# Decoder with differential attention, gated delta rule, MLA, FFN and experts

A Trainium2 kernel in raw Bass, and a series of changes to it. Each change is traced through the code, then its result is given.

Each engine runs one long program under `block_`, and hand-placed semaphores order the engines against each other. Matmul results go through four slots of `ps`. `Ring.plan` numbers every stage's fills, the tensor engine raises `ps_full[s]` after a fill, and the reading engine raises `ps_free[s]` after its read; `take`, `full` and `done` turn the ring's numbers into waits. Weights stream from HBM through `WS` = 5 slots of `wring`. The Vector and Scalar engines do norms, gates and softmax steps, GpSimd builds broadcasts and masked blocks for the delta rule and issues cache and state DMAs, and semaphores such as `lam_ready`, `c_ready`, `e_out` and `mx_ready` order the buffers that do not pass through `ps`.

## The inputs

The reference program's inputs, by name, type and shape:

~~~text
x_prompt: float32 [1, 128, 1024]
x_sample: float32 [1, 512, 1024]
state_delta: float32 [1, 1, 2, 4, 128, 128]
cache_diff_k: float32 [1, 1, 4, 128, 128]
cache_diff_v: float32 [1, 1, 4, 128, 128]
cache_mla_ckv: float32 [1, 1, 128, 256]
cache_mla_krope: float32 [1, 1, 128, 64]
c: float32 [1, 1024]
c_ctx: float32 [1024]
mod_w: float32 [2, 1024, 6144]
mod_b: float32 [2, 6144]
norm_mix: float32 [2, 1024]
norm_ffn: float32 [2, 1024]
final_norm: float32 [1024]
ev_w_in: float32 [1, 1024, 3600]
ev_conv_w: float32 [1, 3, 1536]
ev_a_log: float32 [1, 2, 4]
ev_dt_bias: float32 [1, 2, 4]
ev_onorm: float32 [1, 128]
ev_lambda: float32 [1, 4, 64]
ev_subln: float32 [1, 128]
ev_w_out: float32 [1, 1024, 1024]
ffn_w_gu: float32 [1, 1024, 5632]
ffn_w_down: float32 [1, 2816, 1024]
od_w_in: float32 [1, 1024, 704]
od_q_norm: float32 [1, 384]
od_kv_norm: float32 [1, 256]
od_w_uq: float32 [1, 384, 1536]
od_w_ukv: float32 [1, 256, 2048]
od_w_out: float32 [1, 1024, 1024]
moe_router: float32 [1, 1024, 8]
moe_w_gu: float32 [1, 8, 1024, 2816]
moe_w_down: float32 [1, 8, 1408, 1024]
~~~

## The kernel

This version passes the check below. Parts that the changes do not touch are left out, as marked.

~~~python
from contextlib import ExitStack
import numpy as np
import concourse.bass as bass
from concourse import mybir
ALU = mybir.AluOpType
ACT = mybir.ActivationFunctionType
AX = mybir.AxisListType
F32 = mybir.dt.float32
U32 = mybir.dt.uint32
P = 128
D = 1024
KD = D // P
SEQ, DEC_SEQ, PAST = 128, 512, 128
T = SEQ + DEC_SEQ
NT = T // P
HT = T // 2
TK = T + PAST
SEGS = ((0, SEQ, 0), (SEQ, T, 1))
H = 4
HC = 8
ROPE = 64
FC = 2816 // P
NE = 8
EC = 1408 // P
WS = 5
WB = 2048
LEVELS = 7
NEG = -30000.0
EPS = 1e-6
LAM_INIT = 0.8 - 0.6
LK = 11
C_ID, C_ONE, C_TRI, C_NEG, C_LVL, C_ROT = 0, 128, 256, 512, 768, 768 + LEVELS * 256
C_IOTA = C_ROT + 128
C_EPS = C_IOTA + 8
C_COLS = C_EPS + 1
S_NORM, S_MODB, S_CONV = 0, 40, 136
S_ONORM, S_SUBLN, S_QN, S_KVN, S_DTB, S_ALOG, S_C = 172, 173, 174, 177, 179, 187, 195
S_COLS = S_C + 16
class Ring:
    def __init__(self, slots):
        self.slots, self.used, self.stages = slots, [0] * slots, {}
    def plan(self, stage, each, turns=1):
        per = [(each - s + self.slots - 1) // self.slots for s in range(self.slots)]
        self.stages[stage] = (list(self.used), per, each, turns)
        self.used = [u + turns * p for u, p in zip(self.used, per)]
    def use(self, stage, j, turn=0):
        before, per, _, _ = self.stages[stage]
        s = j % self.slots
        return s, turn * per[s] + before[s] + j // self.slots
class Steps:
    def __init__(self, eng, sem):
        self.eng, self.sem, self.n, self.off = eng, sem, 0, 0
    def did(self, ins):
        ins.then_inc(self.sem, 1)
        self.n += 1
    def sync(self):
        self.eng.wait_ge(self.sem, self.n + self.off)
    def then(self, ins):
        self.did(ins)
        self.sync()
    def loop(self, turn, each):
        self.start, self.off = self.n, turn * each
    def end(self, each, turns):
        assert self.n - self.start == each, (self.n - self.start, each)
        self.n, self.off = self.start + each * turns, 0
def spread(ap, axis, n):
    v = ap.unsqueeze(axis)
    shape = list(v.shape)
    shape[axis] = n
    return v.broadcast_to(shape)
def attention_items(heads):
    return [(h, t) for h in range(heads) for t in range(NT)]
# ... lines 73 to 83 left out
def program(nc, I, O):
    with ExitStack() as ctx:
        def sb(name, shape, dt=F32):
            return ctx.enter_context(nc.sbuf_tensor(name, shape, dt))
        def sem(name):
            return ctx.enter_context(nc.semaphore(name))
# ... lines 90 to 106 left out
        dsm = sb("dsm", [P, 7, 2, NT, H])
        att = sb("att", [P, 16])
        osd = sb("osd", [P, NT * H])
        ps = ctx.enter_context(nc.psum_tensor("ps", [P, 4, 1024], F32))
        def pair(slot, n=HT):
            return ps[:, slot, :].rearrange("p (b n) -> p b n", b=2)[:, :, 0:n]
        ident, ones = cst[:, C_ID:C_ID + P], cst[:, C_ONE:C_ONE + P]
        tri = [cst[:, C_TRI + d * P:C_TRI + (d + 1) * P] for d in range(2)]
        rot = cst[:, C_ROT:C_ROT + P]
        iota8 = cst[:, C_IOTA:C_IOTA + 8]
        eps = cst[:, C_EPS:C_EPS + 1]
        cos, sin = cossin[:, 0, :], cossin[:, 1, :]
        def chunks(base, n, width):
            return arena[:, base:base + n * width].rearrange("p (n w) -> p n w", n=n)
        xc = xT[:, :].rearrange("p (k t) -> p k t", k=KD)
        tc = tmp[:, :].rearrange("p (k t) -> p k t", k=KD)
        qkvT, zT = chunks(0, 12, T), chunks(7680, 4, T)
        qT, kT, vB = chunks(10240, H, T), chunks(12800, H, TK), chunks(15872, NT + 1, 512)
# ... lines 125 to 129 left out
        oS = chunks(5120, NT, 512)
        dE, dM, dC, dD, dT1 = (tmp[:, i * 1024:(i + 1) * 1024] for i in range(5))
        Sst = [hT[:, :, :].rearrange("p k t -> p (k t)")[:, i * 1024:(i + 1) * 1024] for i in range(2)]
        actT = chunks(0, FC, T)
        yacc = chunks(11 * T, NT, D)
        sg = tmp[:, 0:2 * T].rearrange("p (b t) -> p b t", b=2)
        qn, qr, kn, vC = chunks(0, HC, T), chunks(5120, 4, T), chunks(7680, HC, TK), chunks(13824, NT + 1, 1024)
        krT, ckv, cq = arena[:, 19968:19968 + TK], chunks(20736, 2, TK), chunks(22272, 3, T)
        krraw = arena[:, 24192:24192 + T]
        pC = tmp[:, 0:2 * T].rearrange("p (b t) -> p b t", b=2)
        aC = tmp[:, 2 * T:4 * T].rearrange("p (b t) -> p b t", b=2)
        qraw = tmp[:, 4 * T:6 * T].rearrange("p (b t) -> p b t", b=2)
        g_, beta, gcum, glast, eg, ed, el = (dsm[:, i, :, :, :] for i in range(7))
        w_full = [sem(f"w_full{s}") for s in range(WS)]
        ps_full = [sem(f"ps_full{s}") for s in range(4)]
        ps_free = [sem(f"ps_free{s}") for s in range(4)]
        act_step, dve_step, pool_step = sem("act_step"), sem("dve_step"), sem("pool_step")
        consts_in, x_in, caches_in, mla_caches_in, state_in = (
            sem(n) for n in ("consts_in", "x_in", "caches_in", "mla_caches_in", "state_in"))
        csilu_ready, lam_ready, lam_exp, modA_ready = (
            sem(n) for n in ("csilu_ready", "lam_ready", "lam_exp", "modA_ready"))
        sq_ready, std_ready, hs_ready, h_ready = (sem(n) for n in ("sq_ready", "std_ready", "hs_ready", "h_ready"))
        conv_ready, qkv_ready, cn_sq, cn_out = (sem(n) for n in ("conv_ready", "qkv_ready", "cn_sq", "cn_out"))
        gate_in, gate_e, gate_l, g_ready = (sem(n) for n in ("gate_in", "gate_e", "gate_l", "g_ready"))
        decay_in, decay_out = sem("decay_in"), sem("decay_out")
        mx_ready, a_ready = sem("mx_ready"), sem("a_ready")
        gb_ready, e_in, e_out, c_ready, dt_ready = (
            sem(n) for n in ("gb_ready", "e_in", "e_out", "c_ready", "dt_ready"))
        s_zero, r_ready, vd_ready = sem("s_zero"), sem("r_ready"), sem("vd_ready")
        os_ready, od_ready, on_ready = sem("os_ready"), sem("od_ready"), sem("on_ready")
        top_ready, top_exp, yacc_zero = sem("top_ready"), sem("top_exp"), sem("yacc_zero")
        kv_out, state_out, mla_out, y_out = (sem(n) for n in ("kv_out", "state_out", "mla_out", "y_out"))
        R = Ring(4)
        plan_b, plan_c = attention_plan(H, 2), attention_plan(HC, 1)
        rope_order = [("P", 0)] + [x for c in range(1, 8) for x in (("P", c), ("R", c - 1))] + [("R", 7)]
        uq_order = [("P", 0)] + [x for c in range(1, 4) for x in (("P", c), ("R", c - 1))] + [("R", 3)]
        DL = 4 + 3 * (LEVELS - 1) - 1
        SCAN = [(0, 0), (1, 4), (2, 3), (3, 2), (4, 1)]
        for stage, each, turns in (
                ("lam", 1, 1), ("mod", 2, 12), ("norm0", 1, 1), ("qkv", 12, 1), ("z", 4, 1), ("gat", 1, 1),
                ("qk", 16, 1), ("vb", NT, 1), ("l2", 8, 1), ("att0", len(plan_b), 1), ("obn", H, 1),
                ("cum", 1, 1), ("tri", DL * NT, 1), ("scan", 5 * NT, 1), ("onrm", NT, 1), ("eo", 4, 2),
                ("norm1", 1, 1), ("fgu", 2 * EC, 2), ("fdn", 2, 4),
                ("norm2", 1, 1), ("oi", 7, 1), ("mlan", 2, 1), ("uqn", HC, 1), ("uqr", 8, 1), ("kn", HC, 1),
                ("vv", NT + 1, 1), ("att1", len(plan_c), 1), ("oo", 4, 2),
                ("norm3", 1, 1), ("rt", 1, 1), ("moe", 2 * EC + 6, NE), ("yt", KD, 1), ("norm4", 1, 1)):
            R.plan(stage, each, turns)
        def take(stage, j, turn=0):
            s, n = R.use(stage, j, turn)
            if not (isinstance(n, int) and n == 0):
                nc.tensor.wait_ge(ps_free[s], n)
            return s
        def full(eng, stage, j, turn=0):
            s, n = R.use(stage, j, turn)
            eng.wait_ge(ps_full[s], n + 1)
            return s
        def done(eng, stage, j, turn=0):
            s, n = R.use(stage, j, turn)
            eng.wait_ge(ps_free[s], n + 1)
        W = Ring(WS)
        loads = {
            "mod": (I["w_mod"], WB, 4, 12, lambda j: ("mod", 0)),
            "qkv": (I["w_ev"][0:6], WB, 6, 1, lambda j: ("qkv", 2 * j + 1)),
            "z": (I["w_ev"][6:8], WB, 2, 1, lambda j: ("z", 2 * j + 1)),
            "gat": (I["w_evg"], KD * 16, 1, 1, lambda j: ("gat", 0)),
            "qk": (I["w_ev"][8:12], WB, 4, 1, lambda j: ("qk", rope_order.index(("P", 2 * j + 1)))),
            "vb": (I["w_ev"][12:14], WB, 2, 1, lambda j: ("vb", NT - 1)),
# ... lines 197 to 214 left out
        def block(stage, j, turn=0):
            s, n = W.use(stage, j, turn)
            nc.tensor.wait_ge(w_full[s], 16 * (n + 1))
            return wring[:, s, :]
# ... lines 219 to 240 left out
        def load_stage(sync, stage):
# ... lines 242 to 251 left out
            for j in range(ahead, each):
                load(sync, stage, j, turns - 1)
        def mm(out, lhsT, rhs, first, last):
            return nc.tensor.matmul(out, lhsT, rhs, start=first, stop=last)
        def pe_linear(stage, j, turn, weights, source, n=HT):
            s = take(stage, j, turn)
            out = pair(s, n)
            nk = len(weights)
            for half in range(2):
                for k in range(nk):
                    last = mm(out[:, half, :], weights[k], source(k, half * n, half * n + n), k == 0, k == nk - 1)
            last.then_inc(ps_full[s], 1)
            return s
        def from_h(k, a, b):
            return hT[:, k, a:b]
        def cols(w, nk, width, c):
            return [w[:, k * width + c * P:k * width + (c + 1) * P] for k in range(nk)]
        def pe_lam():
            nc.tensor.wait_ge(consts_in, 16 * 4)
            nc.tensor.wait_ge(lam_ready, 1)
            s = take("lam", 0)
            mm(ps[:, s, 0:2], cst[0:64, C_ONE:C_ONE + P], lam_pr[:, :], True, True).then_inc(ps_full[s], 1)
        def pe_mod():
            nc.tensor.wait_ge(csilu_ready, 1)
            with nc.tensor.Fori(0, 12) as i:
                s = take("mod", 0, i)
                for b in range(4):
                    w = block("mod", b, i)
                    for kk in range(2):
                        k = 2 * b + kk
                        for half in range(2):
                            last = mm(ps[0:2, s, half * 512:(half + 1) * 512], csilu[:, 2 * k:2 * k + 2],
                                      w[:, kk * D + half * 512:kk * D + (half + 1) * 512], k == 0, k == KD - 1)
                last.then_inc(ps_full[s], 1)
                done(nc.tensor, "mod", 0, i)
                s = take("mod", 1, i)
                for j in range(KD):
                    last = mm(ps[:, s, 2 * j:2 * j + 2], tmp[0:2, j * P:(j + 1) * P], ident[0:2, 0:2], True, True)
                last.then_inc(ps_full[s], 1)
        def dve_mod(dve):
            with dve.Fori(0, 12) as i:
                s = full(dve, "mod", 0, i)
                nc.vector.tensor_copy(tmp[0:2, 0:D], ps[0:2, s, :]).then_inc(ps_free[s], 1)
                s = full(dve, "mod", 1, i)
                nc.vector.tensor_tensor(
                    modcol[:, bass.ds(i * 16, 16)].rearrange("p (k c) -> p k c", c=2),
                    ps[:, s, 0:16].rearrange("p (k c) -> p k c", c=2),
                    spread(wsm[:, bass.ds(i * 8 + S_MODB, 8)], 2, 2), ALU.add).then_inc(ps_free[s], 1)
            done(dve, "mod", 1, 11)
            for n, m in enumerate((1, 4, 7, 10)):
                last = nc.vector.scalar_tensor_tensor(
                    modA[:, n, :, :], modcol[:, m * 16:m * 16 + 16].rearrange("p (k c) -> p k c", c=2), 1.0,
                    spread(wsm[:, S_NORM + n * 8:S_NORM + n * 8 + 8], 2, 2), ALU.add, ALU.mult)
            last.then_inc(modA_ready, 1)
        def act_norm(act, n, x_done):
            x_done(act)
            for k in range(KD):
                nc.scalar.activation(tc[:, k, :], xc[:, k, :], ACT.Square).then_inc(sq_ready, 1)
            s = full(act, f"norm{n}", 0)
            nc.scalar.activation(std[:, :].rearrange("p (b n) -> p b n", b=2), pair(s), ACT.Sqrt,
                                 bias=eps, scale=1.0 / D).then_inc(ps_free[s], 1)
            if n < 4:
                m = (0, 3, 6, 9)[n]
                if n == 0:
                    act.wait_ge(modA_ready, 1)
                for k in range(KD):
                    act.wait_ge(hs_ready, 8 * n + k + 1)
                    for a, b, c in SEGS:
                        last = nc.scalar.activation(hT[:, k, a:b], hT[:, k, a:b], ACT.Identity,
                                                    bias=modcol[:, m * 16 + 2 * k + c:m * 16 + 2 * k + c + 1])
                    last.then_inc(h_ready, 1)
        def pe_norm(n):
            s = take(f"norm{n}", 0)
            for k in range(KD):
                nc.tensor.wait_ge(sq_ready, 8 * n + k + 1)
                for half in range(2):
                    last = nc.tensor.matmul(pair(s)[:, half, :], ones, tc[:, k, half * HT:(half + 1) * HT],
                                            start=(k == 0), stop=(k == KD - 1))
            last.then_inc(ps_full[s], 1)
        def dve_norm(dve, st, n):
# ... lines 332 to 335 left out
            for k in range(KD):
                for a, b, c in (SEGS if n < 4 else ((0, T, 0),)):
                    A = modA[:, n, k, c:c + 1] if n < 4 else wsm[:, S_NORM + 32 + k:S_NORM + 33 + k]
# ... lines 339 to 377 left out
        def pe_even_in():
# ... lines 379 to 393 left out
            for j, (what, c) in enumerate(rope_order):
# ... lines 395 to 398 left out
                else:
                    done(nc.tensor, "qk", rope_order.index(("P", c)))
                    s = take("qk", j)
                    mm(ps[:, s, 0:DEC_SEQ], rot, qkraw[:, c % 2, SEQ:T], True, True).then_inc(ps_full[s], 1)
            w = [block("vb", 0), block("vb", 1)]
            for t in range(NT):
# ... lines 405 to 410 left out
        def act_even_in(act):
            for c in range(12):
                s = full(act, "qkv", c)
                nc.scalar.activation(raw[:, 1:1 + SEQ], ps[:, s, 0:SEQ], ACT.Copy)
                nc.scalar.activation(raw[:, 2 + SEQ:2 + HT], ps[:, s, SEQ:HT], ACT.Copy)
                nc.scalar.activation(raw[:, 2 + HT:2 + T], ps[:, s, 512:512 + HT], ACT.Copy).then_inc(ps_free[s], 1)
                act.wait_ge(conv_ready, c + 1)
                nc.scalar.activation(qkvT[:, c, 0:SEQ], cv[:, 0:SEQ], ACT.Silu)
                nc.scalar.activation(qkvT[:, c, SEQ:T], cv[:, SEQ + 1:T + 1], ACT.Silu).then_inc(qkv_ready, 1)
            for c in range(4):
                s = full(act, "z", c)
                nc.scalar.activation(zT[:, c, :].rearrange("p (b n) -> p b n", b=2), pair(s), ACT.Silu
                                     ).then_inc(ps_free[s], 1)
            act.wait_ge(gate_in, 1)
            gr = gates_sb[:, :].rearrange("p (t c) -> p t c", c=16)
            nc.scalar.activation(gr[:, :, 8:16], gr[:, :, 8:16], ACT.Exp, scale=-1.0)
            nc.scalar.activation(dsm[:, 2, :, :, :].rearrange("p a t h -> p (a t h)"),
                                 dsm[:, 2, :, :, :].rearrange("p a t h -> p (a t h)"), ACT.Exp, scale=-1.0)
            nc.scalar.activation(wsm[:, S_ALOG:S_ALOG + 8], wsm[:, S_ALOG:S_ALOG + 8], ACT.Exp).then_inc(gate_e, 1)
            act.wait_ge(gate_e, 1)
            nc.scalar.activation(dsm[:, 2, :, :, :].rearrange("p a t h -> p (a t h)"),
                                 dsm[:, 2, :, :, :].rearrange("p a t h -> p (a t h)"), ACT.Ln,
                                 bias=ones[:, 0:1]).then_inc(gate_l, 1)
            for c in range(8):
                j = rope_order.index(("P", c))
                if c >= 2:
                    done(act, "qk", rope_order.index(("R", c - 2)))
                s = full(act, "qk", j)
                nc.scalar.activation(qkraw[:, c % 2, :].rearrange("p (b n) -> p b n", b=2), pair(s), ACT.Copy,
                                     scale=64 ** -0.5 if c < H else 1.0).then_inc(ps_free[s], 1)
        def dve_rope(st, raw_in, dst, s, prompt=True):
            nc.vector.tensor_copy(dst[:, 0:SEQ], raw_in[:, 0:SEQ])
            nc.vector.tensor_tensor(dst[:, SEQ:T], raw_in[:, SEQ:T], cos, ALU.mult)
            st.then(nc.vector.tensor_tensor(rtmp, ps[:, s, 0:DEC_SEQ], sin, ALU.mult))
            nc.vector.tensor_tensor(dst[:, SEQ:T], dst[:, SEQ:T], rtmp, ALU.add).then_inc(ps_free[s], 1)
# ... lines 446 to 485 left out
        def attention(heads, streams, stage, order, scores, values, probs, turned, item_base, stat):
# ... lines 487 to 489 left out
            def cells(i):
                return att[:, (i % 2) * 8:(i % 2) * 8 + 8]
# ... lines 492 to 519 left out
            def view(i, ap, s):
                if items[i][1] == 0:
                    return ps[:, s, 0:P], ap[:, 0:P]
                return pair(s), ap.rearrange("p (b n) -> p b n", b=2)
            def dve(eng, st):
                for i in range(len(items) + 2):
                    if i < len(items):
                        h, t = items[i]
                        for st_ in range(streams):
                            s = full(eng, stage, at[("scores", i, st_)])
                            src, _ = view(i, probs(i, st_), s)
                            nc.vector.tensor_reduce(cells(i)[:, st_:st_ + 1], src, AX.X if t == 0 else AX.XY,
                                                    ALU.max, negate=True).then_inc(mx_ready, 1)
                        for st_ in range(streams):
                            done(eng, stage, at[("scores", i, st_)])
# ... lines 535 to 552 left out
            def act(eng):
                for i in range(len(items) + 1):
                    if i < len(items):
                        for st_ in range(streams):
                            eng.wait_ge(mx_ready, (item_base * 2 if streams == 1 else 0) + i * streams + st_ + 1)
                            s, _ = R.use(stage, at[("scores", i, st_)])
                            src, dst = view(i, probs(i, st_), s)
                            nc.scalar.activation(dst, src, ACT.Exp, bias=cells(i)[:, st_:st_ + 1],
                                                 accum_out=cells(i)[:, 2 + st_:3 + st_]).then_inc(ps_free[s], 1)
                    if i >= 1:
# ... lines 563 to 566 left out
        def diff_scores(h, t, st_, a, b):
            r = slice(st_ * ROPE, (st_ + 1) * ROPE)
            return [(qT[r, h, t * P:(t + 1) * P], kT[r, h, a:b])]
        def mla_scores(h, t, st_, a, b):
            r = slice((h % 2) * ROPE, (h % 2 + 1) * ROPE)
            return [(qn[:, h, t * P:(t + 1) * P], kn[:, h, a:b]), (qr[r, h // 2, t * P:(t + 1) * P], krT[r, a:b])]
# ... lines 573 to 576 left out
        def quad(ap):
            return ap.rearrange("p (d h c) -> p d h c", d=2, h=H)
        def per_head(ap):
            return ap.rearrange("p (h c) -> p h c", h=H)
        gb = dT1
        TR = {n: i for i, n in enumerate(["tok", "gram", "grow", "C0"])}
        for lv in range(1, LEVELS):
            for n, what in enumerate(("T1", "XT", "X")):
                TR[(what, lv)] = 4 + 3 * (lv - 1) + n
        def prod(t, what):
            return DL * t + TR[what]
        def pool_delta(pool):
            for t in range(NT):
                if t == 0:
                    pool.wait_ge(g_ready, 1)
                    full(pool, "obn", H - 1)
                    pool.wait_ge(cn_out, 8 + H)
                else:
                    full(pool, "tri", prod(t - 1, ("XT", LEVELS - 1)))
                for d in range(2):
                    last = nc.gpsimd.tensor_copy(quad(gb)[:, d, :, :], spread(g_[:, d, t, :], 2, P))
                last.then_inc(gb_ready, 1)
                done(pool, "tri", prod(t, "gram"))
                for lv in range(LEVELS):
                    if lv == 1:
                        pool.wait_ge(dt_ready, t + 1)
                        full(pool, "tri", prod(t, "C0"))
                    if lv > 1:
                        full(pool, "tri", prod(t, ("T1", lv - 1)))
                    for d in range(2):
                        mask = cst[:, C_LVL + (lv * 2 + d) * P:C_LVL + (lv * 2 + d + 1) * P]
                        last = nc.gpsimd.tensor_tensor(quad(dC)[:, d, :, :], quad(dM)[:, d, :, :],
                                                       spread(mask, 1, H), ALU.mult)
                    last.then_inc(c_ready, 1)
        def pe_delta():
            nc.tensor.wait_ge(g_ready, 1)
            nc.tensor.wait_ge(cn_out, 8)
            s = take("cum", 0)
            for d in range(2):
                mm(ps[:, s, d * 20:d * 20 + 20], tri[d], g_[:, d, :, :].rearrange("p t h -> p (t h)"), True, True)
            mm(ps[:, s, 40:80], ones, g_.rearrange("p d t h -> p (d t h)"), True, True).then_inc(ps_full[s], 1)
            for t in range(NT):
                a, b = t * P, (t + 1) * P
                s = take("tri", prod(t, "tok"))
                for h in range(H):
                    nc.tensor.transpose(ps[:, s, h * P:(h + 1) * P], qkvT[:, H + h, a:b], ident)
                for h in range(H):
                    last = nc.tensor.transpose(ps[:, s, 512 + h * P:512 + (h + 1) * P], qkvT[:, 2 * H + h, a:b], ident)
                last.then_inc(ps_full[s], 1)
                s = take("tri", prod(t, "gram"))
                for h in range(H):
                    mm(ps[:, s, h * P:(h + 1) * P], qkvT[:, H + h, a:b], qkvT[:, H + h, a:b], True, True)
                for h in range(H):
                    last = mm(ps[:, s, 512 + h * P:512 + (h + 1) * P], qkvT[:, H + h, a:b], qkvT[:, h, a:b], True, True)
                last.then_inc(ps_full[s], 1)
                nc.tensor.wait_ge(gb_ready, t + 1)
                s = take("tri", prod(t, "grow"))
                for i in range(2 * H):
                    last = mm(ps[:, s, i * P:(i + 1) * P], gb[:, i * P:(i + 1) * P], tri[i // H], True, True)
                last.then_inc(ps_full[s], 1)
                nc.tensor.wait_ge(c_ready, LEVELS * t + 1)
                s = take("tri", prod(t, "C0"))
                for i in range(2 * H):
                    last = nc.tensor.transpose(ps[:, s, i * P:(i + 1) * P], dC[:, i * P:(i + 1) * P], ident)
                last.then_inc(ps_full[s], 1)
                nc.tensor.wait_ge(dt_ready, t + 1)
                for lv in range(1, LEVELS):
                    nc.tensor.wait_ge(c_ready, LEVELS * t + lv + 1)
                    done(nc.tensor, "tri", prod(t, "C0" if lv == 1 else ("X", lv - 1)))
                    s = take("tri", prod(t, ("T1", lv)))
                    for i in range(2 * H):
                        r = slice(i * P, (i + 1) * P)
                        last = mm(ps[:, s, r], dC[:, r], dD[:, r], True, True)
                    last.then_inc(ps_full[s], 1)
                    done(nc.tensor, "tri", prod(t, ("T1", lv)))
# ... lines 652 to 664 left out
        def act_delta(act):
            act.wait_ge(decay_in, 1)
            flat = [dsm[:, i, :, :, :].rearrange("p d t h -> p (d t h)") for i in range(7)]
            nc.scalar.activation(flat[4], flat[2], ACT.Exp)
            nc.scalar.activation(flat[5], flat[5], ACT.Exp)
            nc.scalar.activation(flat[6], flat[3], ACT.Exp).then_inc(decay_out, 1)
            act.wait_ge(kv_out, 32)
            for t in range(NT):
                s = full(act, "tri", prod(t, "tok"))
                nc.scalar.activation(tok[:, t, :], ps[:, s, :], ACT.Copy).then_inc(ps_free[s], 1)
                act.wait_ge(e_in, t + 1)
                nc.scalar.activation(dE, dE, ACT.Exp).then_inc(e_out, 1)
                for lv in range(1, LEVELS):
                    s = full(act, "tri", prod(t, ("T1", lv)))
                    nc.scalar.activation(dT1, ps[:, s, :], ACT.Copy).then_inc(ps_free[s], 1)
        def dve_delta(dve, st):
# ... lines 681 to 686 left out
            for t in range(NT):
                s = full(dve, "tri", prod(t, "grow"))
                if t == 0:
                    dve.wait_ge(cn_out, 8 + H)
# ... lines 691 to 693 left out
                last.then_inc(ps_free[s], 1)
                done(dve, "tri", prod(t, "grow"))
                for d in range(2):
                    last = nc.vector.scalar_tensor_tensor(
                        quad(dE)[:, d, :, :], quad(dE)[:, d, :, :], 0.0,
                        spread(cst[:, C_NEG + d * P:C_NEG + (d + 1) * P], 1, H), ALU.min, ALU.add)
                last.then_inc(e_in, 1)
                dve.wait_ge(e_out, t + 1)
                s = full(dve, "tri", prod(t, "gram"))
                for d in range(2):
                    nc.vector.tensor_tensor(per_head(Ais[:, t, d * 512:(d + 1) * 512]), per_head(ps[:, s, 512:1024]),
                                            quad(dE)[:, d, :, :], ALU.mult)
                    last = nc.vector.tensor_tensor(quad(dM)[:, d, :, :], quad(dE)[:, d, :, :],
                                                   spread(beta[:, d, t, :], 2, P), ALU.mult)
                st.then(last)
                for d in range(2):
                    last = nc.vector.tensor_tensor(quad(dM)[:, d, :, :], per_head(ps[:, s, 0:512]),
                                                   quad(dM)[:, d, :, :], ALU.mult)
                last.then_inc(ps_free[s], 1)
                done(dve, "tri", prod(t, "gram"))
                dve.wait_ge(c_ready, LEVELS * t + 1)
                nc.vector.tensor_tensor(DTs[:, t, :].rearrange("p (i c) -> p i c", c=P), spread(ident, 1, 2 * H),
                                        dC.rearrange("p (i c) -> p i c", c=P), ALU.subtract).then_inc(dt_ready, 1)
                s = full(dve, "tri", prod(t, "C0"))
                nc.vector.tensor_tensor(dD.rearrange("p (i c) -> p i c", c=P), spread(ident, 1, 2 * H),
                                        ps[:, s, :].rearrange("p (i c) -> p i c", c=P), ALU.subtract
                                        ).then_inc(ps_free[s], 1)
                for lv in range(1, LEVELS):
                    sx = full(dve, "tri", prod(t, ("XT", lv)))
                    if lv < LEVELS - 1:
                        s = full(dve, "tri", prod(t, ("X", lv)))
                        done(dve, "tri", prod(t, "C0" if lv == 1 else ("X", lv - 1)))
                        nc.vector.tensor_tensor(dD, dD, ps[:, s, :], ALU.subtract).then_inc(ps_free[s], 1)
                    if lv == 1:
                        dve.wait_ge(dt_ready, t + 1)
                    else:
                        done(dve, "tri", prod(t, ("XT", lv - 1)))
                    nc.vector.tensor_tensor(DTs[:, t, :], DTs[:, t, :], ps[:, sx, :], ALU.subtract
                                            ).then_inc(ps_free[sx], 1)
        sR, sV, sD, sO = dE, dM, dC, dD
        def pe_scan():
            nc.tensor.wait_ge(s_zero, 1)
            nc.tensor.wait_ge(state_in, 16)
            done(nc.tensor, "tri", prod(NT - 1, ("XT", LEVELS - 1)))
            for i, tiles in enumerate(SCAN):
                S = Sst[min(i, 1)]
                if i > 1:
                    done(nc.tensor, "scan", 5 * (i - 1) + 4)
                for n, base in ((0, H), (1, 0)):
                    s = take("scan", 5 * i + n)
                    for j in range(2 * H):
                        d, h = j // H, j % H
                        t = tiles[d]
                        last = mm(ps[:, s, j * P:(j + 1) * P], qkvT[:, base + h, t * P:(t + 1) * P],
                                  S[:, j * P:(j + 1) * P], True, True)
                    last.then_inc(ps_full[s], 1)
                nc.tensor.wait_ge(r_ready, i + 1)
                s = take("scan", 5 * i + 2)
                for j in range(2 * H):
                    r = slice(j * P, (j + 1) * P)
                    last = mm(ps[:, s, r], DTs[:, tiles[j // H], r], sR[:, r], True, True)
                last.then_inc(ps_full[s], 1)
                done(nc.tensor, "scan", 5 * i + 2)
                s = take("scan", 5 * i + 3)
                for j in range(2 * H):
                    r = slice(j * P, (j + 1) * P)
                    last = mm(ps[:, s, r], Ais[:, tiles[j // H], r], sV[:, r], True, True)
                last.then_inc(ps_full[s], 1)
                nc.tensor.wait_ge(vd_ready, i + 1)
# ... lines 763 to 767 left out
        def dve_scan(dve, st):
            dve.wait_ge(decay_out, 1)
            seen = set()
            for i, tiles in enumerate(SCAN):
                S = Sst[min(i, 1)]
                def scaled(out, inp, factor):
                    for d, t in enumerate(tiles):
                        last = nc.vector.tensor_tensor(quad(out)[:, d, :, :], quad(inp)[:, d, :, :],
                                                       spread(factor[:, d, t, :], 2, P), ALU.mult)
                    return last
# ... lines 778 to 823 left out
        def act_onorm(act):
            act.wait_ge(os_ready, 1)
            nc.scalar.activation(osd[:, :], osd[:, :], ACT.Sqrt, bias=eps, scale=1.0 / P).then_inc(od_ready, 1)
        def pe_onorm():
            nc.tensor.wait_ge(on_ready, 1)
            for t in range(NT):
                s = take("onrm", t)
                for h in range(H):
                    last = nc.tensor.transpose(ps[:, s, h * P:(h + 1) * P], oS[:, t, h * P:(h + 1) * P], ident)
                last.then_inc(ps_full[s], 1)
        def pe_out(stage):
            with nc.tensor.Fori(0, 2) as turn:
                for j in range(4):
                    if j % 2 == 0:
                        w = block(stage, j // 2, turn)
                    pe_linear(stage, j, turn, cols(w, KD, 256, j % 2), from_h)
# ... lines 840 to 871 left out
        def dve_up(dve, stage, j, turn, out):
            done(dve, stage, 2 * j, turn)
            s = full(dve, stage, 2 * j + 1, turn)
            nc.vector.tensor_tensor(out.rearrange("p (b n) -> p b n", b=2),
                                    sg[:, j % 2, :].rearrange("p (b n) -> p b n", b=2), pair(s), ALU.mult
                                    ).then_inc(ps_free[s], 1)
        def pe_odd_in():
            nc.tensor.wait_ge(h_ready, 24)
            for c in range(6):
                if c % 2 == 0:
                    w = block("oi", c // 2)
                pe_linear("oi", c, 0, cols(w, KD, 256, c % 2), from_h)
            pe_colnorm("mlan", mla_groups, 12)
            done(nc.tensor, "oi", 5)
            s = take("oi", 6)
            mm(ps[:, s, 0:DEC_SEQ], rot, krraw[:, SEQ:T], True, True).then_inc(ps_full[s], 1)
        def pe_odd_qkv():
            nc.tensor.wait_ge(cn_out, 13)
            def from_cq(k, a, b):
                return cq[:, k, a:b]
# ... lines 892 to 896 left out
            for j, (what, c) in enumerate(uq_order):
                if what == "P":
                    pe_linear("uqr", j, 0, cols(w, 3, 512, c), from_cq)
                else:
                    done(nc.tensor, "uqr", uq_order.index(("P", c)))
                    s = take("uqr", j)
                    mm(ps[:, s, 0:DEC_SEQ], rot, qraw[:, c % 2, SEQ:T], True, True).then_inc(ps_full[s], 1)
            nc.tensor.wait_ge(cn_out, 14)
            nc.tensor.wait_ge(mla_caches_in, 32)
# ... lines 906 to 1022 left out
        def pe_moe_out():
            done(nc.tensor, "moe", 2 * EC + 5, NE - 1)
            for c in range(KD):
                s = take("yt", c)
                for t in range(NT):
                    last = nc.tensor.transpose(ps[:, s, t * P:(t + 1) * P], yacc[:, t, c * P:(c + 1) * P], ident)
                last.then_inc(ps_full[s], 1)
# ... lines 1030 to 1039 left out
        def _(sync):
            sync.dma_start(wsm[:, :], I["wsm"]).then_inc(consts_in, 16)
            sync.dma_start(cst[:, :], I["cst"]).then_inc(consts_in, 16)
            sync.dma_start(lam_in[:, :], I["lam"]).then_inc(consts_in, 16)
            sync.dma_start(cossin[:, :, :], I["cossin"]).then_inc(consts_in, 16)
            for stage in loads:
                load_stage(sync, stage)
                if stage == "mod":
                    sync.dma_start(xT[:, :], I["x"]).then_inc(x_in, 16)
            sync.wait_ge(hs_ready, 8 * 5)
            sync.dma_start(O["y"], hT[:, :, :].rearrange("p k t -> p (k t)")).then_inc(y_out, 16)
            sync.wait_ge(y_out, 16)
        @block_.gpsimd
        def _(pool):
            pool.dma_start(kT[:, :, T:TK], I["ck"]).then_inc(caches_in, 16)
            pool.dma_start(vB[:, NT, :], I["cv"]).then_inc(caches_in, 16)
            done(pool, "qk", 15)
            pool.dma_start(O["dk"], kT[:, :, 0:SEQ]).then_inc(kv_out, 16)
            done(pool, "vb", 0)
            pool.dma_start(O["dv"], vB[:, 0, :]).then_inc(kv_out, 16)
            full(pool, "vb", NT - 1)
            pool.dma_start(Sst[1], I["state"]).then_inc(state_in, 16)
            pool_delta(pool)
            done(pool, "scan", 4)
            pool.dma_start(O["state"], Sst[0]).then_inc(state_out, 16)
            full(pool, "fdn", 1, 3)
            pool.dma_start(ckv[:, :, T:TK], I["cckv"]).then_inc(mla_caches_in, 16)
            pool.dma_start(krT[:, T:TK], I["ckr"]).then_inc(mla_caches_in, 16)
            done(pool, "oi", 6)
            pool.dma_start(O["kr"], krT[0:ROPE, 0:SEQ]).then_inc(mla_out, 16)
            pool.wait_ge(cn_out, 14)
            pool.dma_start(O["ckv"], ckv[:, :, 0:SEQ]).then_inc(mla_out, 16)
            pool.wait_ge(kv_out, 32)
            pool.wait_ge(state_out, 16)
            pool.wait_ge(mla_out, 32)
        @block_.scalar
        def _(act):
            act.wait_ge(consts_in, 16 * 4)
            nc.scalar.activation(csilu[:, :], wsm[:, S_C:S_C + 16], ACT.Silu).then_inc(csilu_ready, 1)
            s = full(act, "lam", 0)
            nc.scalar.activation(lam_e[:, :], ps[:, s, 0:2], ACT.Exp).then_inc(ps_free[s], 1)
            act_norm(act, 0, lambda a: (a.wait_ge(x_in, 16), full(a, "mod", 1, 11)))
            act_even_in(act)
            act.wait_ge(qkv_ready, 12)
            act_colnorm(act, "l2", l2_groups, 0, [1.0] * 8)
            att0[2](act)
            done(act, "att0", len(plan_b) - 1)
            act.wait_ge(cn_out, 8)
            act_colnorm(act, "obn", obn_groups, 8, [1 / P] * H)
            act_delta(act)
            act_onorm(act)
            act_norm(act, 1, lambda a: done(a, "eo", 3, 1))
            with act.Fori(0, 2) as turn:
                for j in range(EC):
                    act_gate(act, "fgu", j, turn)
            act_norm(act, 2, lambda a: done(a, "fdn", 1, 3))
            act_odd_in(act)
            act_odd_qkv(act)
            att1[2](act)
            act_norm(act, 3, lambda a: done(a, "oo", 3, 1))
            act.wait_ge(top_ready, 1)
            nc.scalar.activation(tw[:, 0, :], tw[:, 0, :], ACT.Exp).then_inc(top_exp, 1)
            with act.Fori(0, NE) as e:
                for j in range(EC):
                    act_gate(act, "moe", j, e)
            act_norm(act, 4, lambda a: done(a, "yt", KD - 1))
        @block_.vector
        def _(dve):
            st = Steps(dve, dve_step)
            dve.wait_ge(consts_in, 16 * 4)
            for i in range(2):
                last = nc.vector.tensor_tensor(lam_pr[:, i:i + 1], lam_in[:, 2 * i:2 * i + 1],
                                               lam_in[:, 2 * i + 1:2 * i + 2], ALU.mult)
            last.then_inc(lam_ready, 1)
            for col in (0, 1 + SEQ, 2 + T):
                last = nc.vector.memset(raw[:, col:col + 1], 0.0)
            st.then(last)
            done(dve, "lam", 0)
            st.then(nc.vector.tensor_tensor(neglam[:, :], lam_e[:, 1:2], lam_e[:, 0:1], ALU.subtract))
            st.then(nc.vector.tensor_scalar(neglam[:, :], neglam[:, :], -LAM_INIT, None, ALU.add))
            st.then(nc.vector.tensor_scalar(wsm[:, S_SUBLN:S_SUBLN + 1], wsm[:, S_SUBLN:S_SUBLN + 1],
                                            1.0 - LAM_INIT, None, ALU.mult))
            dve_mod(dve)
            dve_norm(dve, st, 0)
            dve_even_in(dve, st)
            dve_colnorm(dve, st, "l2", l2_groups)
            dve.wait_ge(caches_in, 32)
            att0[1](dve, st)
            dve_colnorm(dve, st, "obn", obn_groups)
            nc.vector.memset(Sst[0], 0.0).then_inc(s_zero, 1)
            dve_delta(dve, st)
            dve_scan(dve, st)
            dve_residual(dve, "eo", 4, 2, 2)
            dve_norm(dve, st, 1)
            with dve.Fori(0, 2) as turn:
                for j in range(EC):
                    dve_up(dve, "fgu", j, turn, arena[:, bass.ds((turn * EC + j) * T, T)])
            dve_residual(dve, "fdn", 2, 4, 5)
            dve_norm(dve, st, 2)
            dve_odd(dve, st)
            att1[1](dve, st)
            dve_residual(dve, "oo", 4, 2, 8)
            dve_norm(dve, st, 3)
            dve_router(dve, st)
            dve_moe(dve)
            dve_moe_out(dve)
            dve_norm(dve, st, 4)
        @block_.tensor
        def _(pe):
            pe_lam()
            pe_mod()
            pe_norm(0)
            pe_even_in()
            pe_colnorm("l2", l2_groups, 0)
            pe.wait_ge(caches_in, 32)
            att0[0]()
            pe_colnorm("obn", obn_groups, 8)
            pe_delta()
            pe_scan()
            pe_onorm()
            done(pe, "onrm", NT - 1)
            pe.wait_ge(cn_out, 12)
            pe_out("eo")
            pe_norm(1)
            pe_ffn()
            pe_norm(2)
            pe_odd_in()
            pe_odd_qkv()
            done(pe, "vv", NT)
            done(pe, "uqr", 7)
            att1[0]()
            done(pe, "att1", len(plan_c) - 1)
            pe_out("oo")
            pe_norm(3)
            pe_router()
            pe_moe()
            pe_moe_out()
            pe_norm(4)
def kernel(**inputs):
# ... lines 1179 to 1182 left out
    def cut(w, ncols):
        k, n = w.shape
        return w.reshape(k // P, P, n // ncols, ncols).transpose(2, 1, 0, 3).reshape(n // ncols, P, -1)
    def col(w):
        return w.reshape(-1, P).T
    def rows(w):
        return _np.broadcast_to(w.reshape(1, -1), (P, w.size))
    def gate_up(w, nf):
        return w.reshape(KD, P, 2, nf, P).transpose(3, 1, 0, 2, 4).reshape(nf, P, KD * 256)
# ... lines 1192 to 1258 left out
    I = {n[3:]: nc.dram_tensor(n, a.shape, F32, kind="ExternalInput").ap() for n, a in arrays.items()}
    O = {n: nc.dram_tensor(f"out_{n}", s, F32, kind="ExternalOutput").ap() for n, s in outs.items()}
# ... lines 1261 to 1272 left out
~~~

## The check

Each version is built for the chip and then run in the instruction-level simulator with its race detector on. The run must end, and the outputs must be finite and agree with the reference within bounds. A version can fail by a data race (a PSUM bank conflict among them), a semaphore race, a deadlock, NaN or inf, wrong values, a read of memory that it has not written, or a refusal by the build. The simulator fills memory that was never written with NaN and refuses most reads of bytes that still belong to an earlier tile.

## Change 1, to the kernel above

This one passes the check and is taken as given; a later change starts from it.

~~~diff
--- before.py
+++ after.py
@@ -153,8 +153,8 @@
         gate_in, gate_e, gate_l, g_ready = (sem(n) for n in ("gate_in", "gate_e", "gate_l", "g_ready"))
         decay_in, decay_out = sem("decay_in"), sem("decay_out")
         mx_ready, a_ready = sem("mx_ready"), sem("a_ready")
-        gb_ready, e_in, e_out, c_ready, dt_ready = (
-            sem(n) for n in ("gb_ready", "e_in", "e_out", "c_ready", "dt_ready"))
+        gb_ready, e_in, e_out, mt_ready, c_ready, dt_ready = (
+            sem(n) for n in ("gb_ready", "e_in", "e_out", "mt_ready", "c_ready", "dt_ready"))
         s_zero, r_ready, vd_ready = sem("s_zero"), sem("r_ready"), sem("vd_ready")
         os_ready, od_ready, on_ready = sem("os_ready"), sem("od_ready"), sem("on_ready")
         top_ready, top_exp, yacc_zero = sem("top_ready"), sem("top_exp"), sem("yacc_zero")
~~~

## Change 2, to the kernel above

~~~diff
--- before.py
+++ after.py
@@ -166,7 +166,7 @@
         DL = 4 + 3 * (LEVELS - 1) - 1
         SCAN = [(0, 0), (1, 4), (2, 3), (3, 2), (4, 1)]
         for stage, each, turns in (
-                ("lam", 1, 1), ("mod", 2, 12), ("norm0", 1, 1), ("qkv", 12, 1), ("z", 4, 1), ("gat", 1, 1),
+                ("lam", 2, 1), ("mod", 2, 12), ("norm0", 1, 1), ("qkv", 12, 1), ("z", 4, 1), ("gat", 1, 1),
                 ("qk", 16, 1), ("vb", NT, 1), ("l2", 8, 1), ("att0", len(plan_b), 1), ("obn", H, 1),
                 ("cum", 1, 1), ("tri", DL * NT, 1), ("scan", 5 * NT, 1), ("onrm", NT, 1), ("eo", 4, 2),
                 ("norm1", 1, 1), ("fgu", 2 * EC, 2), ("fdn", 2, 4),
@@ -269,8 +269,9 @@
         def pe_lam():
             nc.tensor.wait_ge(consts_in, 16 * 4)
             nc.tensor.wait_ge(lam_ready, 1)
-            s = take("lam", 0)
-            mm(ps[:, s, 0:2], cst[0:64, C_ONE:C_ONE + P], lam_pr[:, :], True, True).then_inc(ps_full[s], 1)
+            for i in range(2):
+                s = take("lam", i)
+                mm(ps[:, s, 0:1], cst[0:64, C_ONE:C_ONE + P], lam_pr[:, i:i + 1], True, True).then_inc(ps_full[s], 1)
         def pe_mod():
             nc.tensor.wait_ge(csilu_ready, 1)
             with nc.tensor.Fori(0, 12) as i:
@@ -1076,8 +1077,9 @@
         def _(act):
             act.wait_ge(consts_in, 16 * 4)
             nc.scalar.activation(csilu[:, :], wsm[:, S_C:S_C + 16], ACT.Silu).then_inc(csilu_ready, 1)
-            s = full(act, "lam", 0)
-            nc.scalar.activation(lam_e[:, :], ps[:, s, 0:2], ACT.Exp).then_inc(ps_free[s], 1)
+            for i in range(2):
+                s = full(act, "lam", i)
+                nc.scalar.activation(lam_e[:, i:i + 1], ps[:, s, 0:1], ACT.Exp).then_inc(ps_free[s], 1)
             act_norm(act, 0, lambda a: (a.wait_ge(x_in, 16), full(a, "mod", 1, 11)))
             act_even_in(act)
             act.wait_ge(qkv_ready, 12)
@@ -1115,6 +1117,7 @@
                 last = nc.vector.memset(raw[:, col:col + 1], 0.0)
             st.then(last)
             done(dve, "lam", 0)
+            done(dve, "lam", 1)
             st.then(nc.vector.tensor_tensor(neglam[:, :], lam_e[:, 1:2], lam_e[:, 0:1], ALU.subtract))
             st.then(nc.vector.tensor_scalar(neglam[:, :], neglam[:, :], -LAM_INIT, None, ALU.add))
             st.then(nc.vector.tensor_scalar(wsm[:, S_SUBLN:S_SUBLN + 1], wsm[:, S_SUBLN:S_SUBLN + 1],
~~~

The change splits the `lam` product into two one-column matmuls in separate `ps` slots, each with its own exponential into `lam_e`. Two things are to be checked: whether the `ps_full` and `ps_free` counts of `mod` and later stages agree with the increments made under the new `lam` plan, and whether both columns of `lam_e` are complete before the `neglam` subtraction reads them.

`R.plan("lam", 2, 1)` gives `per` = [1, 1, 0, 0], so `used` is [1, 1, 0, 0] when `mod` is planned. The two matmuls take slots 0 and 1 and raise each slot's `ps_full` to 1; the two exponentials raise each slot's `ps_free` to 1. In turn `i` of `mod` both indices have n = `i + 1`. `take` therefore waits for one `lam` release plus `i` earlier turns, and `full` waits for `i + 2` fills. After twelve turns each slot has 13 releases, which is the n of `norm0` on slot 0 and of `qkv` chunk 1 on slot 1. Later stages build on the same `used` list, so their counts agree as well.

`lam_e[:, 0:1]` is written by the exponential that raises `ps_free[0]` to 1, and `lam_e[:, 1:2]` by the one that raises `ps_free[1]` to 1. The next release of either slot is in `dve_mod`, which the Vector engine reaches only after both `done` waits. A count of 1 can thus come only from the Scalar engine, and the subtraction reads two finished columns.

Verdict: it passes the check.

Result: the version passed the check.

## Change 3, to the kernel above

~~~diff
--- before.py
+++ after.py
@@ -1115,6 +1115,7 @@
                 last = nc.vector.memset(raw[:, col:col + 1], 0.0)
             st.then(last)
             done(dve, "lam", 0)
+            done(dve, "lam", 1)
             st.then(nc.vector.tensor_tensor(neglam[:, :], lam_e[:, 1:2], lam_e[:, 0:1], ALU.subtract))
             st.then(nc.vector.tensor_scalar(neglam[:, :], neglam[:, :], -LAM_INIT, None, ALU.add))
             st.then(nc.vector.tensor_scalar(wsm[:, S_SUBLN:S_SUBLN + 1], wsm[:, S_SUBLN:S_SUBLN + 1],
~~~

The change adds a second wait, `done(dve, "lam", 1)`, on the Vector engine before it computes `neglam`. Two things are to be checked: whether the `ps_free` count that `R.use` returns for `lam` index 1 is reached without the Vector engine first passing this wait, and whether both columns of `lam_e` are complete when the subtraction reads them.

`lam` is planned with one use, so `per` is [1, 0, 0, 0]. `R.use("lam", 1)` checks no bound: it returns slot 1 and n = 0, and the new `done` waits for `ps_free[1]` at 1. Slot 1's first fill is the second group of `pe_mod`'s turn 0. In front of it PE stands at `done(nc.tensor, "mod", 0, i)`, which needs `ps_free[0]` at 2. The `lam` exponential gave 1; the second increment is the copy into `tmp` in `dve_mod`, behind the Vector engine's new wait.

The first release of slot 1 is `dve_mod`'s add into `modcol`, also behind that wait. The Scalar engine's release in `act_even_in` comes after `act_norm(act, 0, ...)`, whose `x_done` includes `full(a, "mod", 1, 11)`: `ps_full[1]` at 12, while it is 0 because PE is held in turn 0.

One activation writes all of `lam_e[:, :]` and raises `ps_free[0]` to 1, so `done(dve, "lam", 0)` already covers both columns. The subtraction is still never reached: the Vector engine waits for slot 1, PE waits for the Vector engine, and the kernel deadlocks.

Verdict: it deadlocks.

Result: the version deadlocked.

~~~text
DeadlockException: Deadlock detected!
simulate(): machine quiescent with 8 timeline(s) still parked — deadlock:
  Core 0: ACT waits for SP, SP waits for PE, PE waits for ACT.
  The program has branches, so an instruction said to be still to come may never run.
  Core 0: ACT is stuck at I-645 (EventSemaphore, just before kernel.py:309): x_in (Sem117) is 0 and must be >= 16. SP I-103 (DMACopy, kernel.py:1048) would add 16, but comes 10 instructions after I-8785, where SP is stuck.
  Core 0: SP is stuck at I-8785 (FusedRegOps, just before kernel.py:240): ps_full0 (Sem105) is 2 and must be >= 3. PE I-3822 (Matmult, kernel.py:255) adds 1 on each pass of its loop, and PE is stuck in that loop at I-3826; 136 more instructions would add to it.
[cut]
~~~

## Change 4, on top of change 1

~~~diff
--- before.py
+++ after.py
@@ -596,7 +596,7 @@
                 for d in range(2):
                     last = nc.gpsimd.tensor_copy(quad(gb)[:, d, :, :], spread(g_[:, d, t, :], 2, P))
                 last.then_inc(gb_ready, 1)
-                done(pool, "tri", prod(t, "gram"))
+                pool.wait_ge(mt_ready, t + 1)
                 for lv in range(LEVELS):
                     if lv == 1:
                         pool.wait_ge(dt_ready, t + 1)
@@ -711,6 +711,7 @@
                                                    quad(dM)[:, d, :, :], ALU.mult)
                 last.then_inc(ps_free[s], 1)
                 done(dve, "tri", prod(t, "gram"))
+                nc.vector.tensor_copy(att[:, 0:1], ones[:, 0:1]).then_inc(mt_ready, 1)
                 dve.wait_ge(c_ready, LEVELS * t + 1)
                 nc.vector.tensor_tensor(DTs[:, t, :].rearrange("p (i c) -> p i c", c=P), spread(ident, 1, 2 * H),
                                         dC.rearrange("p (i c) -> p i c", c=P), ALU.subtract).then_inc(dt_ready, 1)
~~~

The change makes `pool_delta` wait on `mt_ready`, raised by a new one-column copy into `att` in `dve_delta`, instead of on the `gram` release. Two things are to be checked: whether `mt_ready` at `t + 1` implies that both halves of `dM` are written, and whether the copy into `att[:, 0:1]` is ordered against every attention access to that column.

The last of the four multiplies into `dM` raises the `gram` slot's `ps_free`, and `done(dve, "tri", prod(t, "gram"))` makes the Vector engine wait for it. The queue is strict FIFO, so both halves are written before the copy starts. The copy raises `mt_ready` once per tile, reaching `t + 1` at tile `t`, the number Pool waits for. It stands in front of `dve.wait_ge(c_ready, LEVELS * t + 1)`, and the `gb_ready` that the `grow` fill needs is raised before Pool waits, so the two engines do not wait on each other.

Column 0 of `att` is the negated maximum of stream 0 for even items. In `att0` the reduce writes it and the exponential reads it as bias; the Vector engine's `done` on each score slot follows that read. Moreover `e_out` at `t + 1` comes from `act_delta`, behind `att0[2](act)` on the Scalar engine's FIFO queue.

For `att1`, the Vector engine passes the `c_ready` wait only after Pool saw `mt_ready`, so each copy has finished before any later reduce. That reduce rewrites the column before its `mx_ready` lets the Scalar engine read it.

Verdict: it passes the check.

Result: the version passed the check.
